# A change to a kernel

A Trainium2 kernel in raw Bass. Each change is traced through the code before it is run; then its result is given, and at the end why.

## The inputs

From the reference program:

~~~python
D_MODEL = 1024
BATCH = 1
SEQ = 256
DEPTH = 2
N_A = DEPTH // 2
N_B = DEPTH - N_A
D_FF = ((8 * D_MODEL // 3) + 255) // 256 * 256
RET_DK = 256
RET_HEADS = D_MODEL // RET_DK
RET_DV = 2 * D_MODEL // RET_HEADS
RET_CHUNK = 128
RET_ROT_BASE = 10000.0
ATT_HD = 64
ATT_QH = D_MODEL // ATT_HD
ATT_KVH = ATT_QH // 8
ATT_G = ATT_QH // ATT_KVH
WINDOW = 128
ROPE_THETA = 10000.0
NORM_EPS = 1e-6
NEG_INF = -1e30
kernel_name = "yoco_retention_swa_sink_macaron"
_drawn_inputs = setup_inputs
def setup_inputs(seed: int = 0) -> dict:
    key = jax.random.key(seed)
    ks = jax.random.split(key, 20)
    f32 = jnp.float32
    def w(k, shape, fan_in):
        return jax.random.normal(k, shape, f32) * (fan_in ** -0.5)
    def gain(k, shape):
        return 1.0 + 0.02 * jax.random.normal(k, shape, f32)
    return {
        "x": jax.random.normal(ks[0], (BATCH, SEQ, D_MODEL), f32),
        "ffn1_norm": gain(ks[1], (DEPTH, D_MODEL)),
        "ffn1_w_in": w(ks[2], (DEPTH, D_MODEL, 2 * D_FF), D_MODEL),
        "ffn1_w_out": w(ks[3], (DEPTH, D_FF, D_MODEL), D_FF),
        "mix_norm": gain(ks[4], (DEPTH, D_MODEL)),
        "ffn2_norm": gain(ks[5], (DEPTH, D_MODEL)),
        "ffn2_w_in": w(ks[6], (DEPTH, D_MODEL, 2 * D_FF), D_MODEL),
        "ffn2_w_out": w(ks[7], (DEPTH, D_FF, D_MODEL), D_FF),
        "ret_w_in": w(ks[8], (N_A, D_MODEL, 2 * RET_HEADS * RET_DK + 2 * RET_HEADS * RET_DV), D_MODEL),
        "ret_w_out": w(ks[9], (N_A, RET_HEADS * RET_DV, D_MODEL), RET_HEADS * RET_DV),
        "kv_norm": gain(ks[10], (D_MODEL,)),
        "kv_w": w(ks[11], (D_MODEL, 2 * ATT_KVH * ATT_HD), D_MODEL),
        "k_norm": gain(ks[12], (ATT_HD,)),
        "attn_w_q": w(ks[13], (N_B, D_MODEL, ATT_QH * ATT_HD), D_MODEL),
        "q_norm": gain(ks[14], (N_B, ATT_HD)),
        "attn_sinks": 0.1 * jax.random.normal(ks[15], (N_B, ATT_QH), f32),
        "attn_w_o": w(ks[16], (N_B, ATT_QH * ATT_HD, D_MODEL), ATT_QH * ATT_HD),
    }
def setup_inputs(seed=0):
    import zlib
    import numpy as np
    out = dict(_drawn_inputs(seed))
    spreads = {}
    factors = {'ffn1_norm': 3.987,
     'ffn2_norm': 5.566,
     'kv_norm': 8.0,
     'k_norm': 8.0,
     'q_norm': 8.0,
     'attn_sinks': 8.0}
    for name, (base, spread) in spreads.items():
        noise = np.random.default_rng([zlib.crc32(name.encode()), seed]).standard_normal(out[name].shape)
        drawn = base * np.exp(spread * noise) if base else spread * noise
        out[name] = __import__('jax').numpy.asarray(drawn.astype(out[name].dtype))
    for name, factor in factors.items():
        out[name] = (out[name] * factor).astype(out[name].dtype)
    return out
~~~

## The kernel

This version passes the check below. Parts that the changes do not touch are left out, as marked.

~~~python
import numpy as np
import concourse.bass as bass
from concourse import mybir
F32 = mybir.dt.float32
F32R = mybir.dt.float32r
I32 = mybir.dt.int32
ALU = mybir.AluOpType
ACT = mybir.ActivationFunctionType
AX = mybir.AxisListType
ds = bass.ds
P = 128
T = 256
D = 1024
DT = D // P
F = ((8 * D // 3) + 255) // 256 * 256
FT = F // P
GROUPS = FT // 2
EPS = 1e-6
SQRT_SCALE = 9.0 / 64.0
V_SCALE = (64.0 / 9.0) ** 2
HEADS_R, DK, DV = 4, 256, 512
YT = HEADS_R * DV // P
HEADS_Q, HD, KVH = 16, 64, 2
CH = 8
NEG = -1e30
TWO_0A, TWO_0B, OWN_0, OWN_1, TWO_1A, TWO_1B = range(6)
SOFTMAXES = [(0, 1, 0, 4), (0, 1, 4, 4), (0, 0, 0, CH), (1, 0, 0, CH), (1, 1, 0, 4), (1, 1, 4, 4)]
# ... lines 28 to 37 stand in the diff
OUT_UNIT = FT // 2 * P
PHASES = [("in", 0, 22), ("out", 0, 16), ("ret", 0, 24), ("ret_out", 0, 8), ("in", 1, 22), ("out", 1, 16),
          ("in", 2, 22), ("kv", 0, 1), ("out", 2, 16), ("wq", 0, 4), ("wo", 0, 4), ("in", 3, 22), ("out", 3, 16)]
FIRST, _n = {}, 0
for _kind, _k, _units in PHASES:
    FIRST[_kind, _k] = _n
    _n += _units
UNITS = _n
def columns(u):
    for kind, k, n in PHASES:
        if FIRST[kind, k] <= u < FIRST[kind, k] + n:
            return OUT_UNIT if kind == "out" else UNIT
    return 0
NORMS = 6
KV_GAIN = 6
FFN_NORM = (0, 2, 3, 5)
RET, ATT = 1, 4
LATE_NORMS = (0, 5)
HEAD_SUMS = HEADS_R
CREDIT = 2
def sums_before(m):
    return m + (HEAD_SUMS if m > RET else 0)
def added_for(m):
    return DT * (m + 1) + (HEAD_SUMS if m > RET else 0)
class Chain:
    def __init__(self, eng, sem):
        self.eng, self.sem, self.n, self.i, self.per = eng, sem, 0, 0, 0
    def step(self, ins):
        ins.then_inc(self.sem, 1)
        self.n += 1
        self.eng.wait_ge(self.sem, self.n + self.per * self.i)
    def enter(self, i, per):
        self.i, self.per, self.start = i, per, self.n
    def leave(self, times):
        assert self.n - self.start == self.per, (self.n - self.start, self.per)
        self.n = self.start + self.per * times
        self.i = self.per = 0
def trunk(nc, x_t, gains, w_in, w_out, w_ret, w_ret_out, w_kv, w_q, w_o, rot, decay, rope, head_gains,
# ... lines 76 to 79 left out
    stage = at("stage", [P, SLOTS, UNIT], F32, base)
    w_hi = at("w_hi", [P, SLOTS, UNIT], F32R, base + 32768)
    w_lo = at("w_lo", [P, SLOTS, UNIT], F32R, base + 65536)
# ... lines 83 to 141 left out
    ps = nc.alloc_psum_tensor("ps", [P, 8, 512], F32)
    SUM, FIRST_SUM = 7, 3
    sem = nc.alloc_semaphore
    landed = [sem(f"landed{s}") for s in range(SLOTS)]
    hi_ready, lo_ready = sem("hi_ready"), sem("lo_ready")
# ... lines 147 to 161 left out
    tile_done, out_lo_half, x_done = sem("tile_done"), sem("out_lo_half"), sem("x_done")
# ... lines 163 to 172 left out
    q_squared, roped = ([[sem(f"{n}{c}{t}") for t in range(2)] for c in range(2)] for n in ("q_squared", "roped"))
    qt_done, qt_ready = ([[sem(f"{n}{c}{t}") for t in range(2)] for c in range(2)] for n in ("qt_done", "qt_ready"))
    s_done, max_ready, exp_done, sums_ready = sem("s_done"), sem("max_ready"), sem("exp_done"), sem("sums_ready")
    p_scaled, p_ready = sem("p_scaled"), sem("p_ready")
    pt_done, pt_ready = ([[sem(f"{n}{e}{r}") for r in range(2)] for e in range(len(SOFTMAXES))]
                         for n in ("pt_done", "pt_ready"))
# ... lines 179 to 187 left out
    def scores(e, j):
        i = (j - SOFTMAXES[e][2]) // 2
        return ps[:, SCORE_BANKS[e][j % 2], i * keys(e):(i + 1) * keys(e)]
    def scores_by_head(e):
        even, odd = SCORE_BANKS[e]
        n = SOFTMAXES[e][3] // 2
        return ps[:, even:odd + 1, 0:n * keys(e)].rearrange("q p (i k) -> q i p k", k=keys(e))
    def wo_tile(d):
        return ps[:, WO_BANKS[d // 2], d % 2 * T:(d % 2 + 1) * T]
    def same(ap, n):
        return ap.rearrange("p (a c) -> p a c", a=1).broadcast_to([P, n, ap.shape[1]])
    with nc.Block() as block:
        @block.sync
        def _(sp):
            def load(src, u, j, i=0):
                if not isinstance(i, int) or u >= SLOTS:
                    sp.wait_ge(lo_ready, u - SLOTS + 1 + 4 * i)
                n = src.shape[2]
                sp.dma_start(stage[:, u % SLOTS, 0:n].rearrange("p (a n) -> p a n", a=1),
                             src[ds(j + 4 * i, 1), :, :].rearrange("a p n -> p a n")).then_inc(landed[u % SLOTS], 16)
            sources = {"in": w_in, "out": w_out, "ret": w_ret, "ret_out": w_ret_out, "kv": w_kv, "wq": w_q, "wo": w_o}
            for kind, k, n in PHASES:
                u, j = FIRST[kind, k], k * n
                peeled = 2 * SLOTS if u == 0 else 0
                if peeled:
                    for d in range(DT):
                        s, cols = quarter(d)
                        sp.dma_start(stage[:, s, cols], w_in[s, :, cols]).then_inc(
                            first_landed[d] if d % 4 < 3 else landed[s], 16)
                        sp.dma_start(x[:, d, :], x_t[:, d, :]).then_inc(x_loaded[d], 16)
                    for q in range(2):
                        cols = slice(q * UNIT // 2, (q + 1) * UNIT // 2)
                        sp.dma_start(stage[:, 2, cols], w_in[2, :, cols]).then_inc(
# ... lines 221 to 231 left out
                rounds = (n - peeled) // SLOTS
                if rounds > 1:
                    with sp.Fori(0, rounds) as i:
                        for e in range(SLOTS):
                            load(sources[kind], u + peeled + e, j + peeled + e, i)
                    peeled += rounds * SLOTS
# ... lines 238 to 244 left out
        def _(act):
            def split(u, i=0):
                n, s = columns(u), u % SLOTS
                if not n:
                    return
                if u >= SLOTS:
                    act.wait_ge(used, u - SLOTS + 1 + 4 * i)
                act.wait_ge(landed[s], 16 * (u // SLOTS + 1) + 16 * i)
                nc.scalar.activation(w_hi[:, s, 0:n], stage[:, s, 0:n], ACT.Copy).then_inc(hi_ready, 1)
# ... lines 254 to 261 left out
            def in_evac(f, g, i=0):
                u, c = FIRST["in", f] + 2 * g, GROUPS * f + g + 1 + 2 * i
# ... lines 264 to 278 left out
            def first_groups(f):
                u, c = FIRST["in", f], GROUPS * f
# ... lines 281 to 288 left out
            def out_evac(n, d, done, units, scale, i=0, per=0, bank=None):
                c = DT * n + d + 1 + per * i
                bank = 4 + d % 2 if bank is None else bank
                early = units[:1] if n == RET and d == 0 else ()
# ... lines 293 to 305 left out
            def ffn(f):
                m, u = FFN_NORM[f], FIRST["in", f]
# ... lines 308 to 325 left out
                if f == 2:
                    act.wait_ge(used, FIRST["kv", 0] + 1)
# ... lines 328 to 335 left out
                    split(FIRST["kv", 0] + 4)
                u = FIRST["out", f]
# ... lines 338 to 343 left out
            def ret_head(c):
                u = FIRST["ret", 0] + 6 * c
# ... lines 346 to 374 left out
                act.wait_ge(sum_added, added_for(RET) + c)
# ... lines 376 to 385 left out
            def squares(c, t):
                act.wait_ge(roped[c][t], 1)
                nc.scalar.activation(q_sq[c][:, t, :], ps[:, 2 * c + t, :], ACT.Square).then_inc(q_squared[c][t], 1)
# ... lines 389 to 393 left out
            def exps(e):
# ... lines 395 to 401 left out
                nc.scalar.activation(sm[:, e, 2, h0:h0 + n], sm[:, e, 2, h0:h0 + n], ACT.Exp).then_inc(exp_done, 1)
            def scaled_p(e):
                c, b, h0, n = SOFTMAXES[e]
                s = (s_two if b else s_own)[c]
                act.wait_ge(sums_ready, e + 1)
                for j in range(h0, h0 + n):
                    ins = nc.scalar.activation(s[:, j, :], s[:, j, :], ACT.Copy, scale=sm[:, e, 4, j:j + 1])
                ins.then_inc(p_scaled, 1)
            def rows_of_p(e, r):
                c, b, h0, n = SOFTMAXES[e]
                pt = pt_two if b else pt_own
                heads = 4 // (1 + b)
                first = h0 + heads * r
                if c:
                    act.wait_ge(o_done[first // 4], 2)
                act.wait_ge(pt_done[e][r], 1)
                nc.scalar.activation(pt[:, first:first + heads, :, :],
                                     ps[:, P_T_BANKS[e][r], :].rearrange("p (a k n) -> p a k n", a=heads, n=P),
                                     ACT.Copy).then_inc(pt_ready[e][r], 1)
            def output_hi(k):
                act.wait_ge(o_done[k], 2)
                nc.scalar.activation(o_t[:, 2 * k:2 * k + 2, 0:T],
                                     ps[:, VALUE_BANKS[k], :].rearrange("p (a n) -> p a n", a=2),
                                     ACT.Copy).then_inc(o_hi[k], 1)
            def attention():
                u, v = FIRST["wo", 0], FIRST["in", 3]
                keys_to_rows()
                squares(0, 1)
                heads_to_rows(0, 1)
                exps(TWO_0A)
                exps(TWO_0B)
                split(u)
                squares(0, 0)
                heads_to_rows(0, 0)
                scaled_p(TWO_0A)
                scaled_p(TWO_0B)
                exps(OWN_0)
# ... lines 439 to 465 stand in the diff
                output_hi(3)
                for d in range(DT):
                    h_hi_tile(ATT + 1, d)
                    if d in (4, 7):
                        split(v + {4: 2, 7: 3}[d])
            act.dma_start(gain[:], gains).then_inc(gains_loaded, 16)
            for d in range(DT):
                s, cols = quarter(d)
                act.wait_ge(first_landed[d] if d % 4 < 3 else landed[s], 16)
                nc.scalar.activation(w_hi[:, s, cols], stage[:, s, cols], ACT.Copy).then_inc(
                    first_hi if d % 4 < 3 else hi_ready, 1)
                h_hi_tile(0, d)
            for q in range(2):
                act.wait_ge(landed[2] if q else half_landed, 16)
                cols = slice(q * UNIT // 2, (q + 1) * UNIT // 2)
                nc.scalar.activation(w_hi[:, 2, cols], stage[:, 2, cols], ACT.Copy).then_inc(
                    hi_ready if q else half_hi, 1)
            for k in range(4):
                nc.scalar.activation(x_sq[:, 2 * k:2 * k + 2, :], x[:, 2 * k:2 * k + 2, :],
                                     ACT.Square).then_inc(x_squared, 1)
            split(3)
            ffn(0)
            for c in range(HEADS_R):
                ret_head(c)
            store_y(HEADS_R - 1)
            u = FIRST["ret_out", 0]
            for d in range(DT):
                out_evac(RET, d, u + d + 1, (u + 4 + d,), 1.0, bank=d)
            ffn(1)
            ffn(2)
            attention()
            ffn(3)
        @block.vector
        def _(dve):
            chain = Chain(dve, dve_chain)
            def split(u, i=0, per=4):
                n, s = columns(u), u % SLOTS
                if not n:
                    return
                dve.wait_ge(hi_ready, u + 1 + per * i)
                nc.vector.tensor_tensor(w_lo[:, s, 0:n], stage[:, s, 0:n], w_hi[:, s, 0:n].bitcast(F32),
                                        ALU.subtract).then_inc(lo_ready, 1)
# ... lines 508 to 531 left out
            def h_lo_tile(m, d, i=0, per=0):
                dve.wait_ge(h_hi, DT * m + d + 1 + per * i)
                nc.vector.scalar_tensor_tensor(
                    h[:, ds(d + per * i, 1), T:2 * T], x[:, ds(d + per * i, 1), :],
                    gain[:, ds(m * DT + d + per * i, 1)], h[:, ds(d + per * i, 1), 0:T].bitcast(F32),
                    ALU.mult, ALU.subtract).then_inc(h_lo, 1)
            def in_evac(f, g, i=0):
                u, n = FIRST["in", f] + 2 * g, GROUPS * f + g + 1 + 2 * i
# ... lines 540 to 557 left out
            def gated(g, n, i=0):
# ... lines 559 to 565 left out
                nc.vector.tensor_tensor(act_t[:, ds(2 * g + 4 * i, 2), T:2 * T], t[:, 0:2, :], hi.bitcast(F32),
                                        ALU.subtract).then_inc(a_ready, 1)
            def first_groups(f):
                u, n = FIRST["in", f], GROUPS * f
# ... lines 570 to 581 left out
            def out_evac(n, d, units, scale, i=0, per=0, bank=None):
                c = DT * n + d + 1 + per * i
                bank = 4 + d % 2 if bank is None else bank
                early = units[:1] if n == RET and d == 0 else ()
                for u in early:
                    split(u)
                dve.wait_ge(out_lo_half, c - (DT if n > ATT else 0))
# ... lines 589 to 599 left out
            def ffn(f):
# ... lines 601 to 613 left out
                if f == 2:
                    for d in range(DT):
                        dve.wait_ge(kvh_hi, d + 1)
                        nc.vector.scalar_tensor_tensor(
                            h_kv[:, d, T:2 * T], x[:, d, :], gain[:, KV_GAIN * DT + d:KV_GAIN * DT + d + 1],
                            h_kv[:, d, 0:T].bitcast(F32), ALU.mult, ALU.subtract).then_inc(kvh_lo, 1)
                in_evac(f, 9)
                in_evac(f, 10)
                if f == 2:
                    split(FIRST["kv", 0] + 4)
                    shared_k()
                u = FIRST["out", f]
# ... lines 626 to 666 left out
            def q_rope(c, t):
# ... lines 668 to 671 left out
                if t == c:
                    dve.wait_ge(used, FIRST["wq", 0] + 2 * c + 2)
# ... lines 674 to 676 left out
            def token_columns():
                dve.wait_ge(sum_done, sums_before(ATT) + 1)
                nc.vector.tensor_scalar(col_v[:], ps[:, SUM, T:T + 4], EPS * HD / D, EPS * EPS * HD, ALU.mult,
                                        ALU.add).then_inc(sum_read, 1)
                dve.wait_ge(sum_read, sums_before(ATT) + 1)
            def q_scale(c, first, n):
                cols = slice(CH * first, CH * (first + n))
                ss, sv, sr = hs[0][:, cols], hs[1][:, cols], hs[2 + c][:, cols]
                for t in range(first, first + n):
                    dve.wait_ge(q_squared[c][t], 1)
# ... lines 687 to 693 left out
            def ret_head(c):
                u = FIRST["ret", 0] + 6 * c
# ... lines 696 to 701 left out
                def rotate(j, dst, cs):
# ... lines 703 to 706 left out
                    nc.vector.tensor_tensor(dst[:, 0, :], rot_a[:, 0, :], rot_b[:, 0, :], ALU.subtract)
# ... lines 708 to 736 left out
            def norm_y(c):
                n = sums_before(RET) + 1 + c + 1
# ... lines 739 to 749 left out
            def store_y(c):
                dve.wait_ge(y_hi, c + 1)
                nc.vector.tensor_tensor(y_t[:, 4 * c:4 * c + 4, T:2 * T], y_f[:],
                                        y_t[:, 4 * c:4 * c + 4, 0:T].bitcast(F32), ALU.subtract).then_inc(y_lo, 1)
            def scaled_tables():
                token_sums(RET)
                token_scale(RET)
# ... lines 757 to 761 left out
            def retention():
# ... lines 763 to 766 left out
                u = FIRST["ret_out", 0]
                for d in range(DT):
                    out_evac(RET, d, (u + 4 + d,), 1.0, bank=d)
# ... lines 770 to 775 left out
                                                   ALU.max))
                chain.step(nc.vector.tensor_tensor(mx, mx, hs[2 + c][:, CH * b + h0:CH * b + h0 + n], ALU.mult))
                chain.step(nc.vector.scalar_tensor_tensor(neg, mx, -1.0, neg_sinks[:, heads], ALU.mult, ALU.min))
                nc.vector.tensor_tensor(sk, sinks[:, heads], neg, ALU.add).then_inc(max_ready, 1)
            def softmax_sums(e):
                c, b, h0, n = SOFTMAXES[e]
                dve.wait_ge(exp_done, e + 1)
                sk, den, rden = (sm[:, e, k, h0:h0 + n] for k in (2, 3, 4))
                chain.step(nc.vector.tensor_tensor(den, den, sk, ALU.add))
                return nc.vector.reciprocal(rden, den)
            def softmax_back(e):
                c, b, h0, n = SOFTMAXES[e]
                s = (s_two if b else s_own)[c][:, h0:h0 + n, :]
                chain.step(softmax_sums(e))
                nc.vector.tensor_tensor(
                    s, s, sm[:, e, 4, h0:h0 + n].rearrange("p (g a) -> p g a", a=1).broadcast_to([P, n, keys(e)]),
                    ALU.mult).then_inc(p_ready, 1)
            def out_lo(k):
                dve.wait_ge(o_hi[k], 1)
                dst = o_t[:, 2 * k:2 * k + 2, :]
                nc.vector.tensor_tensor(dst[:, :, T:2 * T],
                                        ps[:, VALUE_BANKS[k], :].rearrange("p (a n) -> p a n", a=2),
                                        dst[:, :, 0:T].bitcast(F32), ALU.subtract).then_inc(o_lo[k], 1)
            def add_wo_tile(d):
                if d < DT - 2:
                    dve.wait_ge(tile_done, d // 2 + 1)
                else:
                    dve.wait_ge(used, FIRST["wo", 0] + 4)
                nc.vector.tensor_tensor(x[:, d, :], x[:, d, :], wo_tile(d), ALU.add).then_inc(x_done, 1)
            def attention():
                u, v = FIRST["wo", 0], FIRST["in", 3]
                dve.wait_ge(mask_loaded, 48)
                q_rope(0, 1)
                token_columns()
                q_scale(0, 1, 1)
# ... lines 811 to 835 stand in the diff
                out_lo(2)
                split(v)
                split(v + 1)
                out_lo(3)
                for d in range(DT + 1):
                    if d < DT:
                        add_wo_tile(d)
                    if d:
                        h_lo_tile(ATT + 1, d - 1)
                split(v + 2)
                split(v + 3)
            def first_sums():
                dve.wait_ge(x_squared, 4)
                half = x_sq[:, 0:4, :]
                chain.step(nc.vector.tensor_tensor(half, half, x_sq[:, 4:8, :], ALU.add))
                chain.step(nc.vector.tensor_tensor(x_sq[:, 0:2, :], x_sq[:, 0:2, :], x_sq[:, 2:4, :], ALU.add))
                nc.vector.tensor_tensor(sq_sum[:], x_sq[:, 0, :], x_sq[:, 1, :], ALU.add).then_inc(sum_added, DT)
            dve.sem_inc(in_free, CREDIT)
            dve.sem_inc(a_ready, CREDIT)
            dve.sem_inc(x_done, CREDIT)
            dve.sem_inc(pair_free, 4)
            dve.sem_inc(y_done, 1)
            nc.vector.memset(ones[:], 1.0).then_inc(ones_ready, 1)
            for d in range(DT):
                s, cols = quarter(d)
                if d % 4 < 3:
                    dve.wait_ge(first_hi, 3 * s + d % 4 + 1)
                else:
                    dve.wait_ge(hi_ready, s + 1)
                nc.vector.tensor_tensor(w_lo[:, s, cols], stage[:, s, cols], w_hi[:, s, cols].bitcast(F32),
                                        ALU.subtract).then_inc(first_lo if d % 4 < 3 else lo_ready, 1)
                h_lo_tile(0, d)
            for q in range(2):
                if q:
                    dve.wait_ge(hi_ready, 3)
# ... lines 871 to 873 left out
                nc.vector.tensor_tensor(w_lo[:, 2, cols], stage[:, 2, cols], w_hi[:, 2, cols].bitcast(F32),
                                        ALU.subtract).then_inc(lo_ready if q else half_lo, 1)
            first_sums()
            split(3)
            ffn(0)
            retention()
            ffn(1)
            ffn(2)
            attention()
            ffn(3)
        @block.gpsimd
        def _(pool):
            def square_sum(m):
                pool.wait_ge(sum_done, sums_before(m))
                pool.wait_ge(x_done, CREDIT + DT * (m - 1) + 1)
                nc.gpsimd.tensor_tensor(sq_sum[:], x[:, 0, :], x[:, 0, :], ALU.mult).then_inc(sum_added, 1)
                with pool.Fori(0, DT - 1) as i:
                    pool.wait_ge(sum_added, added_for(m) - DT + 1 + i)
                    pool.wait_ge(x_done, CREDIT + DT * (m - 1) + 2 + i)
                    nc.gpsimd.tensor_tensor(sq[:].rearrange("p (a n) -> p a n", a=1), x[:, ds(i + 1, 1), :],
                                            x[:, ds(i + 1, 1), :], ALU.mult).then_inc(sq_done, 1)
                    pool.wait_ge(sq_done, (DT - 1) * (m - 1) + 1 + i)
                    nc.gpsimd.tensor_tensor(sq_sum[:], sq_sum[:], sq[:], ALU.add).then_inc(sum_added, 1)
            pool.wait_ge(rope_loaded, 32)
            for w in range(2):
                for k in range(2):
                    nc.gpsimd.tensor_tensor(tables[:, w, k, :, :], rope_raw[:, k, :, :],
                                            same(gain_raw[:, w, k, :], 2), ALU.mult).then_inc(tables_ready, 1)
            pool.wait_ge(tables_ready, 4)
            square_sum(RET)
            ysf = y_sq[:].rearrange("p a n -> p (a n)")
            with pool.Fori(0, HEADS_R) as i:
                pool.wait_ge(y_squared, i + 1)
                nc.gpsimd.tensor_tensor(ysf[:, 0:512], ysf[:, 0:512], ysf[:, 512:1024], ALU.add).then_inc(y_half, 1)
                pool.wait_ge(y_half, i + 1)
                pool.wait_ge(sum_done, sums_before(RET) + 1 + i)
                nc.gpsimd.tensor_tensor(sq_sum[:], ysf[:, 0:T], ysf[:, T:2 * T], ALU.add).then_inc(sum_added, 1)
# ... lines 911 to 916 stand in the diff
            def matmul(out_, w, x_, start, stop):
                return nc.tensor.matmul(out_, w, x_, start=start, stop=stop)
            def weight_block(bank, slot, b, moving, first, last):
                cols = slice(b * P, (b + 1) * P)
                matmul(ps[:, bank, :], w_hi[:, slot, cols], moving, first, False)
                return matmul(ps[:, bank, 0:T], w_lo[:, slot, cols], moving[:, 0:T], False, last)
            def whole_block(bank, slot, b, acts, first, last):
                cols = slice(b * P, (b + 1) * P)
                matmul(ps[:, bank, 0:T], w_hi[:, slot, cols], acts[:, 0:T], first, False)
                matmul(ps[:, bank, 0:T], w_hi[:, slot, cols], acts[:, T:2 * T], False, False)
                return matmul(ps[:, bank, 0:T], w_lo[:, slot, cols], acts[:, 0:T], False, last)
            def token_block(out_, slot, cols, acts, t, first, last):
                hi, lo = acts[:, t * P:(t + 1) * P], acts[:, T + t * P:T + (t + 1) * P]
                matmul(out_, hi, w_hi[:, slot, cols], first, False)
                matmul(out_, lo, w_hi[:, slot, cols], False, False)
                return matmul(out_, hi, w_lo[:, slot, cols], False, last)
            def norm_sum(m):
                pe.wait_ge(sum_added, added_for(m))
                if m != ATT:
                    last = matmul(ps[:, FIRST_SUM if m in LATE_NORMS else SUM, 0:T], ones[:], sq_sum[:], True, True)
                if m in (3, ATT):
                    for t in range(2):
                        last = matmul(ps[:, SUM, T + 2 * t:T + 2 * t + 2], sq_sum[:, t * P:(t + 1) * P],
                                      ones[:, 0:2], True, True)
                last.then_inc(sum_done, 1)
            def in_group(f, g, i=0):
                m, u = FFN_NORM[f], FIRST["in", f] + 2 * g
                pe.wait_ge(in_free, GROUPS * f + g + 1 + 2 * i)
                if g == 0 and m - 1 == RET:
                    pe.wait_ge(x_done, CREDIT + DT * (m - 1) + 4)
                if g == (2 if m in LATE_NORMS else 1):
                    pe.wait_ge(sum_read, sums_before(m) + 1)
                for part in range(2):
                    if u + part > 2 or not isinstance(i, int):
                        pe.wait_ge(lo_ready, u + part + 1 + 4 * i)
                    for k in range(4):
                        kt = 4 * part + k
                        if u + part < 2:
                            if k < 3:
                                pe.wait_ge(first_lo, kt - part + 1)
                            else:
                                pe.wait_ge(lo_ready, part + 1)
                        if u + part == 2 and k in (0, 2) and isinstance(i, int):
                            if k:
                                pe.wait_ge(lo_ready, 3)
                            else:
                                pe.wait_ge(half_lo, 1)
                        if g == 0:
                            pe.wait_ge(h_lo, DT * m + kt + 1)
                        for o in range(4):
                            last = weight_block(4 * (g % 2) + o, (u + part) % SLOTS, 4 * k + o, h[:, kt, :],
                                                kt == 0, kt == DT - 1)
                        if g == 0 and kt == 5 and m not in LATE_NORMS:
                            norm_sum(m)
                        if m in LATE_NORMS and g == 1 and kt == 4 and isinstance(i, int):
                            pe.wait_ge(in_free, CREDIT + GROUPS * f + 1)
                            norm_sum(m)
                    if part == 0:
                        last.then_inc(used, 1)
                last.then_inc(used, 1)
            def ffn(f):
                m = FFN_NORM[f]
                in_group(f, 0)
                late = f in (0, 3)
                if late:
                    in_group(f, 1)
                    in_group(f, 2)
# ... lines 984 to 996 left out
            def out_tile(f, d, i, block=weight_block):
                m, u0 = FFN_NORM[f], FIRST["out", f]
                pe.wait_ge(x_done, DT * m + d + 1 + 2 * i)
                for part in range(2):
                    u = u0 + 2 * d + part
                    pe.wait_ge(lo_ready, u + 1 + 4 * i)
                    for b in range(FT // 2):
# ... lines 1004 to 1006 left out
                        last = block(4 + d, u % SLOTS, b, act_t[:, k, :], k == 0, k == FT - 1)
                    last.then_inc(used, 1)
            def shared_kv():
                u = FIRST["kv", 0]
                pe.wait_ge(in_free, CREDIT + GROUPS * 2 + GROUPS - 1)
                pe.wait_ge(kvh_lo, DT)
                pe.wait_ge(lo_ready, u + 1)
                for t in range(2):
                    for k in range(DT):
                        last = token_block(ps[:, 6 + t, 0:2 * KVH * HD], u % SLOTS, slice(256 * k, 256 * (k + 1)),
                                           h_kv[:, k, :], t, k == 0, k == DT - 1)
                last.then_inc(used, 1)
            def pair(u, banks, i):
                pe.wait_ge(lo_ready, u + 1 + 12 * i)
                for k in range(DT):
                    if u == FIRST["ret", 0]:
                        pe.wait_ge(h_lo, DT * RET + k + 1)
                    for o in range(2):
                        last = weight_block(banks + o, u % SLOTS, 2 * k + o, h[:, k, :], k == 0, k == DT - 1)
                last.then_inc(used, 1)
            def ret_head(hh, i):
                u, c = FIRST["ret", 0] + 6 * hh, hh + 2 * i
# ... lines 1029 to 1033 left out
                for part in range(2):
                    pe.wait_ge(lo_ready, u + 3 + part + 12 * i)
                    for t in range(2):
                        for k in range(4):
                            kt = 4 * part + k
                            last = token_block(ps[:, t, :], (u + 2 + part) % SLOTS, slice(512 * k, 512 * (k + 1)),
# ... lines 1040 to 1058 left out
            def head_sum(c):
                pe.wait_ge(sum_added, added_for(RET) + c)
                pe.wait_ge(sum_read, sums_before(RET) + c)
                matmul(ps[:, SUM, 0:T], ones[:], sq_sum[:], True, True).then_inc(sum_done, 1)
            def retention():
# ... lines 1064 to 1066 left out
                u0 = FIRST["ret_out", 0]
# ... lines 1068 to 1070 left out
                for d in range(4):
                    pe.wait_ge(lo_ready, u0 + d + 1)
                    for k in range(half):
                        weight_block(d, (u0 + d) % SLOTS, k, y_t[:, k, :], k == 0, False)
# ... lines 1075 to 1077 left out
                for d in range(DT):
                    if d >= 4:
                        pe.wait_ge(lo_ready, u0 + d + 1)
                    for k in range(half if d < 4 else 0, YT):
                        last = weight_block(d, (u0 + d) % SLOTS, k, y_t[:, k, :], k == 0, k == YT - 1)
                    last.then_inc(used, 1)
            def q_tiles(c, t, kts=range(DT)):
                u = FIRST["wq", 0] + 2 * c
                for kt in kts:
                    part, k = kt // 4, kt % 4
                    if k == 0:
                        pe.wait_ge(lo_ready, u + part + 1)
                    if (c, t) == (0, 1):
                        pe.wait_ge(h_lo, DT * ATT + kt + 1)
                    last = token_block(ps[:, 2 * c + t, :], (u + part) % SLOTS, slice(512 * k, 512 * (k + 1)),
# ... lines 1093 to 1107 left out
            def q_transposes(c, t):
                pe.wait_ge(roped[c][t], 1)
                for p in range(4):
                    last = nc.tensor.transpose(ps[:, Q_T_BANKS[c][t], p * P:(p + 1) * P],
                                               q_a[:, t, p * P:(p + 1) * P], ident[:])
                last.then_inc(qt_done[c][t], 1)
            def masks(e):
                c, b, h0, n = SOFTMAXES[e]
                own = mask_r[:] if b else mask_r[:, P:2 * P]
                for bank in SCORE_BANKS[e]:
                    matmul(ps[:, bank, 0:n // 2 * keys(e)].rearrange("p (a n) -> p a n", a=n // 2), ident_r[:],
                           same(own, n // 2), True, False)
            def head_scores(e):
                c, b, h0, n = SOFTMAXES[e]
                pe.wait_ge(qt_ready[c][b], 1)
                for j in range(h0, h0 + n):
                    rows = slice(j % 2 * HD, (j % 2 + 1) * HD)
                    last = matmul(scores(e, j), q_t[c][rows, j // 2, b * P:(b + 1) * P], k_t[rows, c, 0:keys(e)],
                                  False, j >= h0 + n - 2)
                last.then_inc(s_done, 1)
            def transposed_p(e, r):
                c, b, h0, n = SOFTMAXES[e]
                s = (s_two if b else s_own)[c]
                if e in SCALED_BY_ACT:
                    pe.wait_ge(p_scaled, e + 1)
                else:
                    pe.wait_ge(p_ready, e + 1 - len(SCALED_BY_ACT))
                for q in range(4):
                    tile = 4 * r + q
                    head, kb = (tile // 2, tile % 2) if b else (tile, 0)
                    last = nc.tensor.transpose(ps[:, P_T_BANKS[e][r], q * P:(q + 1) * P],
                                               s[:, h0 + head, kb * P:(kb + 1) * P], ident[:])
                last.then_inc(pt_done[e][r], 1)
            def values(e, k):
                c, b, h0, n = SOFTMAXES[e]
                pt = pt_two if b else pt_own
                if b:
                    pe.wait_ge(pt_ready[e][0], 1)
                    pe.wait_ge(pt_ready[e][1], 1)
                else:
                    pe.wait_ge(pt_ready[e][k % 2], 1)
                for p in range(2):
                    pair = 2 * (k % 2) + p
                    for kb in range(1 + b):
                        for m in range(2):
                            last = matmul(ps[m * HD:(m + 1) * HD, VALUE_BANKS[k], p * T + b * P:p * T + (b + 1) * P],
                                          v_sb[:, c, kb, :], pt[:, 2 * pair + m, kb, :], kb == 0, kb == b)
                last.then_inc(o_done[k], 1)
            def wo_tiles(j, tiles=range(DT)):
                u = FIRST["wo", 0] + j
                pe.wait_ge(lo_ready, u + 1)
                pe.wait_ge(o_lo[j], 1)
                for d in tiles:
                    for k in range(2):
                        cols, o = slice((DT * k + d) * P, (DT * k + d + 1) * P), o_t[:, 2 * j + k, :]
                        matmul(wo_tile(d), w_hi[:, u % SLOTS, cols], o[:, 0:T], j == 0 and k == 0 and d % 2 == 0, False)
                        matmul(wo_tile(d), w_hi[:, u % SLOTS, cols], o[:, T:2 * T], False, False)
                        last = matmul(wo_tile(d), w_lo[:, u % SLOTS, cols], o[:, 0:T], False,
                                      j == 3 and k == 1 and d % 2 == 1)
                    if d == DT - 1:
                        last.then_inc(used, 1)
                    elif j == 3 and d % 2:
                        last.then_inc(tile_done, 1)
            def attention():
                key_transposes()
                q_tiles(0, 1)
                q_tiles(0, 0, range(2))
                pe.wait_ge(masks_ready, 1)
                masks(TWO_0A)
                norm_sum(ATT)
                q_tiles(0, 0, range(2, 3))
                q_transposes(0, 1)
                pe.wait_ge(kt_ready, 1)
                pe.wait_ge(sum_read, sums_before(ATT) + 1)
                masks(TWO_0B)
                q_tiles(0, 0, range(3, 4))
                head_scores(TWO_0A)
                q_tiles(0, 0, range(4, 5))
                head_scores(TWO_0B)
                q_tiles(0, 0, range(5, DT))
                q_tiles(1, 0, range(0, 6))
                pe.wait_ge(q_squared[0][1], 1)
                q_transposes(0, 0)
                pe.wait_ge(exp_done, TWO_0A + 1)
                masks(OWN_0)
                q_tiles(1, 0, range(6, DT))
                head_scores(OWN_0)
                q_tiles(1, 1)
                pe.wait_ge(q_squared[0][0], 1)
                transposed_p(TWO_0A, 0)
# ... lines 1198 to 1245 stand in the diff
                values(TWO_1B, 3)
                wo_tiles(2, range(4, DT))
                wo_tiles(3)
            pe.wait_ge(ones_ready, 1)
            for _ in range(WARM_UP):
                matmul(ps[:, 0, 0:P], ones[:], ones[:], True, True)
            ffn(0)
            retention()
            ffn(1)
            ffn(2)
            attention()
            ffn(3)
def constants():
    f = np.float32
    freq = (f(1.0) / (f(10000.0) ** np.linspace(0.0, 1.0, DK // 2, dtype=f))).astype(f)
    ang = (np.arange(T, dtype=f)[None, :] * freq[:, None]).astype(f)
    rot = np.stack([np.cos(ang), np.sin(ang)], axis=1).astype(f)
    lg = np.log(1.0 - 2.0 ** (-5.0 - np.arange(HEADS_R, dtype=np.float64)))
    diff = np.arange(T)[None, None, :] - np.arange(P)[:, None, None]
    decay = np.where(diff >= 0, np.exp(np.maximum(diff, 0) * lg[None, :, None]), 0.0).astype(f)
    inv = (f(1.0) / (f(10000.0) ** (np.arange(0, HD, 2, dtype=f) / f(HD)))).astype(f)
    ang = (np.arange(T, dtype=f)[:, None] * inv[None, :]).astype(f)
    cos, sin = np.cos(ang), np.sin(ang)
    rope = np.stack([np.concatenate([cos, cos], 1), np.concatenate([-sin, sin], 1)]).astype(f)
    rope = rope.reshape(2, 2, P, HD).transpose(2, 0, 1, 3)
    rel = np.arange(P)[:, None] + P - np.arange(2 * P)[None, :]
    mask = np.where((rel >= 0) & (rel < P), 0.0, NEG).astype(f)
    return rot, decay, np.ascontiguousarray(rope), mask, np.eye(P, dtype=f)
def kernel(**inputs):
    import concourse.bacc as bacc
    from concourse.bass_utils import run_bass_kernel_spmd
    a = {k: np.asarray(v) for k, v in inputs.items()}
    x_t = a["x"][0].T.reshape(DT, P, T).transpose(1, 0, 2)
    norms = [a["ffn1_norm"][0], a["mix_norm"][0], a["ffn2_norm"][0], a["ffn1_norm"][1], a["mix_norm"][1],
             a["ffn2_norm"][1], a["kv_norm"]]
# ... lines 1281 to 1316 left out
~~~

## The check

Each version is built for the chip and then run in the instruction-level simulator with its race detector on. The run must end, and the outputs must be finite and agree with the reference within bounds. A version can fail by a data race, a semaphore race, a deadlock, NaN or inf, wrong values, a read of memory that it has not written, or a refusal by the build. The simulator fills memory that was never written with NaN and refuses most reads of bytes that still belong to an earlier tile.

## Change 1, to the kernel above

~~~diff
--- before.py
+++ after.py
@@ -28,10 +28,10 @@
 SCALED_BY_ACT = (TWO_0A, TWO_0B)
 K_BANK = 6
 Q_T_BANKS = ((1, 3), (2, 3))
-SCORE_BANKS = ((4, 5), (6, 7), (4, 5), (4, 5), (6, 7), (1, 2))
-P_T_BANKS = ((0, 1), (6, 7), (0, 1), (7, 0), (2, 1), (1, 2))
-VALUE_BANKS = (0, 0, 7, 0)
-WO_BANKS = (3, 4, 5, 6)
+SCORE_BANKS = ((4, 5), (6, 7), (4, 5), (4, 5), (6, 7), (6, 7))
+P_T_BANKS = ((0, 1), (6, 7), (0, 1), (1, 0), (1, 0), (1, 0))
+VALUE_BANKS = (0, 0, 6, 7)
+WO_BANKS = (3, 2, 4, 5)
 WARM_UP = 9
 SLOTS = 4
 UNIT = 2048
@@ -439,27 +439,27 @@
                 squares(1, 0)
                 rows_of_p(TWO_0A, 0)
                 rows_of_p(TWO_0A, 1)
+                rows_of_p(TWO_0B, 0)
+                squares(1, 1)
                 heads_to_rows(1, 0)
-                rows_of_p(TWO_0B, 0)
                 rows_of_p(TWO_0B, 1)
-                squares(1, 1)
                 rows_of_p(OWN_0, 0)
+                rows_of_p(OWN_0, 1)
                 heads_to_rows(1, 1)
-                rows_of_p(OWN_0, 1)
-                split(u + 1)
                 output_hi(0)
                 exps(OWN_1)
+                split(u + 1)
+                output_hi(1)
                 exps(TWO_1A)
-                output_hi(1)
                 split(u + 2)
+                rows_of_p(OWN_1, 0)
+                rows_of_p(OWN_1, 1)
                 exps(TWO_1B)
-                split(u + 3)
-                rows_of_p(OWN_1, 0)
                 rows_of_p(TWO_1A, 0)
                 rows_of_p(TWO_1A, 1)
-                rows_of_p(OWN_1, 1)
+                split(u + 3)
+                output_hi(2)
                 split(v)
-                output_hi(2)
                 rows_of_p(TWO_1B, 0)
                 rows_of_p(TWO_1B, 1)
                 split(v + 1)
@@ -811,25 +811,24 @@
                 nc.vector.tensor_scalar(neg_sinks[:], sinks[:], -1.0, None, ALU.mult)
                 softmax_front(TWO_0A)
                 softmax_front(TWO_0B)
-                split(u - 1)
                 q_rope(0, 0)
                 softmax_sums(TWO_0A).then_inc(sums_ready, 1)
                 softmax_sums(TWO_0B).then_inc(sums_ready, 1)
                 q_scale(0, 0, 1)
                 softmax_front(OWN_0)
                 q_rope(1, 0)
-                split(u)
+                softmax_back(OWN_0)
                 q_rope(1, 1)
-                softmax_back(OWN_0)
                 q_scale(1, 0, 2)
                 softmax_front(OWN_1)
                 out_lo(0)
                 softmax_front(TWO_1A)
                 softmax_back(OWN_1)
+                dve.wait_ge(lo_ready, u + 1)
+                split(u + 1)
+                out_lo(1)
+                softmax_back(TWO_1A)
                 softmax_front(TWO_1B)
-                out_lo(1)
-                split(u + 1)
-                softmax_back(TWO_1A)
                 split(u + 2)
                 softmax_back(TWO_1B)
                 split(u + 3)
@@ -911,6 +910,11 @@
             square_sum(2)
             square_sum(3)
             square_sum(ATT)
+            for u in (FIRST["wo", 0] - 1, FIRST["wo", 0]):
+                pool.wait_ge(lo_ready, u)
+                pool.wait_ge(hi_ready, u + 1)
+                nc.gpsimd.tensor_tensor(w_lo[:, u % SLOTS, :], stage[:, u % SLOTS, :],
+                                        w_hi[:, u % SLOTS, :].bitcast(F32), ALU.subtract).then_inc(lo_ready, 1)
             square_sum(5)
         @block.tensor
         def _(pe):
@@ -1198,48 +1202,49 @@
                 transposed_p(TWO_0A, 1)
                 transposed_p(TWO_0B, 0)
                 transposed_p(TWO_0B, 1)
+                pe.wait_ge(q_squared[1][0], 1)
+                q_transposes(1, 0)
                 pe.wait_ge(exp_done, OWN_0 + 1)
                 masks(OWN_1)
-                pe.wait_ge(q_squared[1][0], 1)
-                q_transposes(1, 0)
-                head_scores(OWN_1)
-                pe.wait_ge(pt_ready[TWO_0B][0], 1)
-                pe.wait_ge(pt_ready[TWO_0B][1], 1)
-                masks(TWO_1A)
-                pe.wait_ge(q_squared[1][1], 1)
-                q_transposes(1, 1)
                 pe.wait_ge(pt_ready[TWO_0A][0], 1)
                 transposed_p(OWN_0, 0)
                 pe.wait_ge(pt_ready[TWO_0A][1], 1)
                 transposed_p(OWN_0, 1)
-                head_scores(TWO_1A)
+                head_scores(OWN_1)
+                pe.wait_ge(q_squared[1][1], 1)
+                q_transposes(1, 1)
+                pe.wait_ge(pt_ready[TWO_0B][0], 1)
+                pe.wait_ge(pt_ready[TWO_0B][1], 1)
+                masks(TWO_1A)
                 pe.wait_ge(pt_ready[OWN_0][0], 1)
                 values(TWO_0A, 0)
                 values(OWN_0, 0)
-                pe.wait_ge(pt_ready[OWN_0][1], 1)
-                masks(TWO_1B)
-                head_scores(TWO_1B)
-                pe.wait_ge(pt_ready[OWN_0][1], 1)
+                head_scores(TWO_1A)
                 wo_tiles(0, range(2))
                 values(TWO_0B, 1)
                 values(OWN_0, 1)
+                wo_tiles(0, range(2, 4))
                 pe.wait_ge(exp_done, OWN_1 + 1)
-                wo_tiles(0, range(2, 6))
+                wo_tiles(0, range(4, DT))
                 pe.wait_ge(exp_done, TWO_1A + 1)
-                wo_tiles(0, range(6, DT))
+                masks(TWO_1B)
+                head_scores(TWO_1B)
                 transposed_p(OWN_1, 0)
                 pe.wait_ge(o_lo[1], 1)
                 transposed_p(OWN_1, 1)
                 wo_tiles(1, range(3))
-                pe.wait_ge(exp_done, TWO_1B + 1)
+                pe.wait_ge(pt_ready[OWN_1][0], 1)
                 transposed_p(TWO_1A, 0)
+                pe.wait_ge(pt_ready[OWN_1][1], 1)
                 transposed_p(TWO_1A, 1)
                 wo_tiles(1, range(3, 6))
+                pe.wait_ge(exp_done, TWO_1B + 1)
                 values(OWN_1, 2)
                 values(TWO_1A, 2)
                 wo_tiles(1, range(6, DT))
+                pe.wait_ge(pt_ready[TWO_1A][0], 1)
+                transposed_p(TWO_1B, 0)
                 pe.wait_ge(pt_ready[TWO_1A][1], 1)
-                transposed_p(TWO_1B, 0)
                 transposed_p(TWO_1B, 1)
                 wo_tiles(2, range(4))
                 values(OWN_1, 3)
~~~

### Trace

**Step 1. Hunks in order.**
- Constants: `SCORE_BANKS[TWO_1B]` becomes (6,7). `P_T_BANKS` for OWN_1, TWO_1A and TWO_1B become (1,0). `VALUE_BANKS` becomes (0,0,6,7). `WO_BANKS` becomes (3,2,4,5).
- ACT `attention`: reorders `rows_of_p`, `squares(1, 1)`, `heads_to_rows`, `exps`, `output_hi` and `split`.
- DVE `attention`: drops `split(u - 1)` and `split(u)`, moves `softmax_back(OWN_0)`, `out_lo(1)` and `softmax_back(TWO_1A)`, and adds `dve.wait_ge(lo_ready, u + 1)`.
- Pool: splits units wo-1 and wo into `w_lo` and increments `lo_ready`.
- PE: reorders masks, transposes, scores, values and `wo_tiles`, with their waits.

**Step 2. Pool splits: can `lo_ready` be met by the wrong increment?** For u = wo-1, Pool waits `lo_ready` >= wo-1, so every DVE split of units 0..wo-2 is complete. Its own increment gives wo, the second trip waits wo, and the result is wo+1. The next DVE increment is `split(u + 1)`, behind `dve.wait_ge(lo_ready, u + 1)`. The increments form one chain. `hi_ready` >= u+1 means that ACT wrote `w_hi` after its `used` wait, so the `w_lo` slot is free as well. The stage reload waits on `lo_ready`, which the Pool instruction itself raises. `columns(u)` is 2048 for wq and wo, so the full slice is right. All operands are in SBUF, legal for GpSimd. The two Pool writes go to different slots, and each instruction works elementwise on its own partitions.

**Step 3. Do consumers of units wo-1 and wo still get them?** `q_tiles(1, 0, range(0, 6))` waits `lo_ready` at wq+4 = wo for part 1. Pool reaches that after `square_sum(ATT)`, which depends on earlier `x_done` and `sum_done`, not on this q tile. The ACT split of unit wo-1 stands in left-out lines, but the removed DVE split needed the same count. `wo_tiles(0)` waits wo+1, met by Pool.

**Step 4. Early PSUM reuse.** q(0,0), q(0,1), q(1,0) and q(1,1) occupy banks 0, 1, 2 and 3. `q_transposes(1, 0)` writes bank 2 after `q_squared[1][0]` and `roped[1][0]`, so both readers are done. `masks(OWN_1)` on 4,5 follows `exp_done` 3. `transposed_p(OWN_0, r)` on 0,1 follows `pt_ready[TWO_0A][r]`. `q_transposes(1, 1)` on bank 3 follows `q_squared[1][1]`. `masks(TWO_1A)` on 6,7 follows both `pt_ready[TWO_0B]`. `values(TWO_0A, 0)` on bank 0 follows `pt_ready[OWN_0][0]`. Each bank has a completion wait.

**Step 5. Could the new order deadlock?** ACT `squares(1, 1)` needs DVE `q_rope(1, 1)`, behind `softmax_back(OWN_0)`, which needs `exp_done` 3, earlier on ACT. PE issues q(1,1) before any wait on these results. PE `head_scores(OWN_1)` needs `heads_to_rows(1, 0)`, which ACT issues before `heads_to_rows(1, 1)`. DVE `softmax_front(OWN_1)` then runs before `out_lo(0)`, and `output_hi(0)` needs only `o_done[0]` = 2, reached before PE waits for `o_lo[0]`. `exps(OWN_1)` follows on ACT, then `split(u + 1)`, with `used` >= wq+2 already met. `head_scores` run in e order, so `s_done` 4, 5, 6 are OWN_1, TWO_1A, TWO_1B. No cycle appears.

**Step 6. Middle PSUM reuse.** `wo_tiles(0, range(2))` takes bank 3 after `head_scores(TWO_1A)` waited for `qt_ready[1][1]`. It waits `o_lo[0]`, so `values(TWO_0B, 1)` may rewrite bank 0. Tiles 2,3 take bank 2 after `qt_ready[1][0]`. Tiles 4..7 take banks 4,5 after `exp_done` 4. `masks(TWO_1B)` takes 6,7 after `exp_done` 5. OWN_1 transposes take bank 1 after `pt_ready[OWN_0][1]` inside `values(OWN_0, 1)`, and bank 0 after `o_lo[1]`. TWO_1A and TWO_1B transposes each wait for the previous reader's `pt_ready`. Values 2 and 3 take 6 and 7 after `exp_done` 6.

**Step 7. The other counts and SBUF buffers.** `softmax_back` runs OWN_0, OWN_1, TWO_1A, TWO_1B, giving `p_ready` 1, 2, 3, 4, as `e + 1 - len(SCALED_BY_ACT)` asks. `rows_of_p(OWN_1, 0)` rewrites `pt_own` heads 0..3 after `o_done[0]` = 2; `rows_of_p(TWO_1B, r)` has first = 4, 6 and waits `o_done[1]`. `split(v)` needs `used` wo+1, issued at d = 7 of `wo_tiles(0)`. These agree.

**Step 8. Who reads the WO banks last, and what does PE write next?** After `wo_tiles(3)` PE enters `ffn(3)`, whose first call is `in_group(f, 0)`. With g = 0 it writes `4 * (g % 2) + o`, banks 0, 1, 2, 3, already at kt = 0 with start True. Before this change only WO bank 3 (tiles 0,1) lay in that range; now bank 2 holds tiles 2,3.

DVE's loop gives: d=0, `add_wo_tile(0)`; d=1, `add_wo_tile(1)` then `h_lo_tile(5, 0)`; d=2, `add_wo_tile(2)` then `h_lo_tile(5, 1)`; d=3, `add_wo_tile(3)`; the last trip is `h_lo_tile(5, 7)`. PE at kt = 0 waits `h_lo` >= 8*5+0+1 = 41, which is `h_lo_tile(5, 0)`. That orders the reads of tiles 0 and 1, hence bank 3, and nothing later.

**Step 9. Does some other wait cover bank 2?** `in_free` at GROUPS*3+1 concerns earlier evacuations and has CREDIT 2. `lo_ready` v+1 comes from `split(v)`, before the add loop. The condition `g == 0 and m - 1 == RET` with its `x_done` wait holds only for m = 2; here m = 5. The `sum_read` wait is for g == 2. `h_lo` 42 and 43, which would follow `add_wo_tile(2)` and `add_wo_tile(3)`, are awaited only at kt = 1 and 2, after the kt = 0 matmuls for all four banks. PE therefore writes bank 2 while `add_wo_tile(2)` and `add_wo_tile(3)` may still be due or running. The Trainium skill's PSUM page says that a TensorE write and a VectorE read in one bank and quadrant must be semaphore-guarded, because hardware does not arbitrate. The start matmul can also overwrite tiles 2,3 before they are added to `x`.

**Step 10. Weighing.** Pool splits, counters and the attention bank reuse all close. The unguarded write of bank 2 at `in_group(3, 0)`, kt = 0, against the DVE reads of WO tiles 2,3 does not. It is unordered on every schedule, and tile 3's read sits behind another `h_lo_tile`, so overlap is likely too. Wrong values would follow from it, but the race detector should report the race first. The forecast is a data race on PSUM bank 2.

Verdict before the run: it fails with a data race (chance of passing: 4 in 100).

### Result

The version failed with a data race.

~~~text
PsumBankConflict: PSUM bank conflict (core 0): PE WRITE(ps) and the earlier DVE READ(ps) both use PSUM bank 2, partitions 0-31, and nothing orders them: the earlier instruction is DVE instruction #746 and engine PE is only synchronized with DVE instructions through #743.
Prior Instruction I-3473 : DVE TensorTensor wait:S[tile_done]>=2 out=[dt.float32@x_52_set+768:[[2048, 128], [1, 256]]] in=[dt.float32@x_52_set+768:[[2048, 128], [1, 256]], dt.float32@ps_set+1280:[[4096, 128], [1, 256]]] op=AluOpType.add  update:S[x_done]++1
Current Instruction I-6492 :  PE Matmult out=[dt.float32@ps_set+1024:[[4096, 128], [1, 512]]] in=[dt.float32r@h_53_set:[[4096, 128], [1, 512]], dt.float32r@w_hi_50_set+6400:[[8192, 128], [1, 128]]] start_tensor_calc=True stop_tensor_calc=False tile_size=(128, 128) tile_position=(0, 0) 
~~~

## Trying a fix

Steps 8 and 9 found it: DVE #746, `I-3473` with `tile_done` >= 2, is `add_wo_tile(2)` reading bank 2; PE `I-6492` is the kt = 0 start matmul of `in_group(3, 0)`, ordered through #743 only. The existing guard, 2 + 8*4 + 4 = 38, covers tiles 0..3.

~~~diff
--- before.py
+++ after.py
@@ -947,5 +947,5 @@
                 m, u = FFN_NORM[f], FIRST["in", f] + 2 * g
                 pe.wait_ge(in_free, GROUPS * f + g + 1 + 2 * i)
-                if g == 0 and m - 1 == RET:
+                if g == 0 and m - 1 in (RET, ATT):
                     pe.wait_ge(x_done, CREDIT + DT * (m - 1) + 4)
                 if g == (2 if m in LATE_NORMS else 1):
~~~

Before the WO adds `x_done` stands at 34, so 38 means that `add_wo_tile(3)` is complete and banks 2 and 3 are free. The adds need only `tile_done`, raised in `wo_tiles(3)`, and ACT's `h_hi`, so no cycle appears. Banks 4 and 5 are rewritten at g = 1, after `h_lo` 48 from `h_lo_tile(5, 7)`. A second fault in left-out lines, hidden so far, remains the main risk. Chance of passing: 88 in 100.

The patched version passed the check.

The run confirms that the `x_done` wait at 38 orders both bank 2 reads before group 0; the patched version was not run on a chip. It cures the fault, but also holds the kt = 0 matmuls on banks 0 and 1, an overlap that the same wait placed before `o == 2` would keep. The forecast's "The adds need only `tile_done`" is false: tiles 6 and 7 wait for `used`. The note before the patch also names the wrong read: `I-3473` adds at `x_52_set+768` and reads `ps_set+1280`, the second half of bank 2, so DVE #746 is `add_wo_tile(3)`, not `add_wo_tile(2)`.

## Why change 1 failed

The deciding rule comes from the message and from the Trainium skill's PSUM page: accesses by two engines to one bank and quadrant must be ordered. Before the change, `WO_BANKS = (3, 4, 5, 6)` left only tiles 0 and 1 in group 0's banks, and the first `h_lo` wait covered both. The page says that the hardware does not arbitrate, so on a chip a collision or an early overwrite can spoil the results.

The trace in hindsight. The trace reached the real cause. Steps 8 and 9 decided it, and the first result confirms the pair that they name. Step 3 leaned on left-out lines for ACT's split of unit wo-1, and the bodies of `heads_to_rows` and `softmax_front`, used in steps 5 and 6, are not printed in full. The patched version passed after a one-line repair elsewhere, which settles in the simulator the doubts over Pool's splits, the counters and the attention banks; it settles nothing for a chip.

To carry over. When PSUM banks are reassigned, find the next phase's first write to each bank and check that it is ordered after the last access by another engine to every tile in that bank, not merely after the first tiles' reads.
